# A change to a kernel

A Trainium2 kernel in Tile. Each change is traced through the code before it is run; then its result is given, and at the end why.

## The inputs

From the reference program:

~~~python
D_MODEL = 1024
BATCH = 1
SEQ = 1024
DEPTH = 1
CHUNK = 64
N_META = 16
Q_BLOCK = 128
EPS = 1e-6
NEG_INF = -1e30
ROPE_BASE = 10000.0
FOX_HEADS = 8
FOX_HEAD_DIM = D_MODEL // (2 * FOX_HEADS)
FOX_WIDTH = FOX_HEADS * FOX_HEAD_DIM
MLA_HEADS = 8
MLA_NOPE_DIM = 64
MLA_ROPE_DIM = 32
MLA_V_DIM = D_MODEL // (2 * MLA_HEADS)
MLA_Q_RANK = D_MODEL // 4
MLA_KV_RANK = D_MODEL // 8
MLA_QK_DIM = MLA_NOPE_DIM + MLA_ROPE_DIM
MLA_WIDTH = MLA_HEADS * MLA_V_DIM
D_MIX = FOX_WIDTH + MLA_WIDTH
IN_SPLITS = (FOX_WIDTH, FOX_WIDTH, FOX_WIDTH, FOX_HEADS, FOX_WIDTH,
             MLA_Q_RANK, MLA_KV_RANK, MLA_ROPE_DIM, MLA_WIDTH)
D_IN = sum(IN_SPLITS)
kernel_name = "hybrid_fox_mla_parallel_heads"
_drawn_inputs = setup_inputs
def setup_inputs(seed: int = 0) -> dict:
    key = jax.random.key(seed)
    ks = jax.random.split(key, 14)
    n = jax.random.normal
    f32 = jnp.float32
    return {
        "x": n(ks[0], (BATCH, SEQ, D_MODEL), f32),
        "meta": n(ks[1], (N_META, D_MODEL), f32),
        "norm_pre": 1.0 + 0.05 * n(ks[2], (DEPTH, D_MODEL), f32),
        "norm_post": 1.0 + 0.05 * n(ks[3], (DEPTH, D_MODEL), f32),
        "w_in": n(ks[4], (DEPTH, D_MODEL, D_IN), f32) * D_MODEL ** -0.5,
        "b_f": 2.0 + 0.5 * n(ks[5], (DEPTH, FOX_HEADS), f32),
        "q_norm": 1.0 + 0.05 * n(ks[6], (DEPTH, MLA_Q_RANK), f32),
        "w_uq": n(ks[7], (DEPTH, MLA_Q_RANK, MLA_HEADS * MLA_QK_DIM), f32) * MLA_Q_RANK ** -0.5,
        "kv_norm": 1.0 + 0.05 * n(ks[8], (DEPTH, MLA_KV_RANK), f32),
        "w_ukv": n(ks[9], (DEPTH, MLA_KV_RANK, MLA_HEADS * (MLA_NOPE_DIM + MLA_V_DIM)), f32) * MLA_KV_RANK ** -0.5,
        "w_out": n(ks[10], (DEPTH, D_MIX, D_MODEL), f32) * D_MIX ** -0.5,
    }
def setup_inputs(seed=0):
    import zlib
    import numpy as np
    out = dict(_drawn_inputs(seed))
    spreads = {}
    factors = {'q_norm': 5.054, 'kv_norm': 3.14}
    for name, (base, spread) in spreads.items():
        noise = np.random.default_rng([zlib.crc32(name.encode()), seed]).standard_normal(out[name].shape)
        drawn = base * np.exp(spread * noise) if base else spread * noise
        out[name] = __import__('jax').numpy.asarray(drawn.astype(out[name].dtype))
    for name, factor in factors.items():
        out[name] = (out[name] * factor).astype(out[name].dtype)
    return out
~~~

## The kernel

This version passes the check below.

~~~python
from collections import deque
from contextlib import ExitStack
import concourse.bass as bass
import concourse.tile as tile
from concourse import mybir
from concourse._compat import with_exitstack
from concourse.masks import make_identity
F32 = mybir.dt.float32
F32R = mybir.dt.float32r
BF16 = mybir.dt.bfloat16
F16 = mybir.dt.float16
I32 = mybir.dt.int32
AF = mybir.ActivationFunctionType
ALU = mybir.AluOpType
AX = mybir.AxisListType
PSUM = bass.MemoryType.PSUM
DRAM = bass.MemoryType.DRAM
P = 128
D = 1024
S = 1024
NM = 16
L = NM + S
NC = D // P
NT = S // P
H = 8
HD = 64
EPS = 1e-6
MASKED = -(2.0**100)
PSCALE = 32768.0
CHUNKS = ((0, 346), (346, 346), (692, 348))
XA = NM + S // 2
XCHUNKS = ((0, 264), (264, 264), (XA, 512))
HALVES = ((0, 512), (512, 512))
COL_FQ, COL_FK, COL_FV, COL_F, COL_FG = 0, 512, 1024, 1536, 1544
COL_CQ, COL_CKV, COL_KR, COL_MG = 2056, 2312, 2440, 2472
@with_exitstack
def hybrid_kernel(ctx, tc, x, meta, norm_pre, norm_post, w_in, b_f, q_norm, w_uq, kv_norm, w_ukv, w_out,
                  rope_nat, rope_q, out):
    nc = tc.nc
    V, A, G, T, SY = nc.vector, nc.scalar, nc.gpsimd, nc.tensor, nc.sync
    def pool(name, bufs=1, space=None, side=None):
        kw = {}
        if space is not None:
            kw["space"] = space
        if side is not None:
            kw["side"] = side
        st = ExitStack()
        return st.enter_context(tc.tile_pool(name=name, bufs=bufs, **kw)), st
    dram, dram_st = pool("dram", space=DRAM)
    ctx.enter_context(dram_st)
    lat_d = dram.tile([2, 4, P, L], F32, name="lat_d")
    vm_d = dram.tile([NT + 1, P, H, 2, HD], F16, name="vm_d")
    og_d = dram.tile([8, P, S], F32, name="og_d")
    mg_d = dram.tile([4, P, S], F32, name="mg_d")
    cum_d = dram.tile([2, H, L], F32, name="cum_d")
    y_d = dram.tile([6, P, D], F32, name="y_d")
    const, const_st = pool("const")
    ctx.enter_context(const_st)
    ident = const.tile([P, P], F32, name="ident")
    make_identity(nc, ident)
    ident16 = const.tile([P, P], BF16, name="ident16")
    V.tensor_copy(ident16, ident)
    tri = const.tile([P, P], BF16, name="tri")
    G.memset(tri, 0.0)
    G.affine_select(tri, tri, pattern=[[-1, P]], compare_op=ALU.is_ge, fill=MASKED, base=0, channel_multiplier=1)
    blk = const.tile([P, 64], BF16, name="blk")
    G.memset(blk, 0.0)
    G.memset(blk[0:64, :], MASKED)
    zo = const.tile([P, 2], F32, name="zo")
    G.memset(zo, 0.0)
    G.memset(zo[64:65, 1:2], 1.0)
    G.memset(zo[96:97, 1:2], 1.0)
    def fill(eng, t, p0, p1, n, k):
        (A.copy if eng is A else eng.tensor_copy)(t[p0:p1, 0:n], zo[p0:p1, k : k + 1].to_broadcast([p1 - p0, n]))
    eps_t = const.tile([P, 1], F32, name="eps_t")
    V.memset(eps_t, EPS)
    tiny = const.tile([P, 1], F32, name="tiny")
    G.memset(tiny, 1e-30)
    ones16 = const.tile([P, P], BF16, name="ones16")
    G.memset(ones16, 1.0)
    inv_f = const.tile([P, 4], F32, name="inv_f")
    inv_m = const.tile([P, 4], F32, name="inv_m")
    gcol = const.tile([P, NC], F32, name="gcol")
    gq = const.tile([P, 2], F32, name="gq")
    gkv = const.tile([P, 1], F32, name="gkv")
    bf = const.tile([P, H], F32, name="bf")
    warm = const.tile([P, 1], F32, name="warm")
    A.activation(warm, eps_t, AF.Sqrt)
    V_pool, V_st = pool("vp", side="left")
    ctx.enter_context(V_st)
    Vt = V_pool.tile([P, NT + 1, H + 1, 2, HD], F16, name="Vt")
    xb_pool, xb_st = pool("xb", side="right")
    ctx.enter_context(xb_st)
    xBh = xb_pool.tile([P, NC, S // 2], F32R, name="xBh")
    xBl = xb_pool.tile([P, NC, S // 2], F32R, name="xBl")
    fw, fw_st = pool("fw", bufs=2, side="right")
    ctx.enter_context(fw_st)
    xa_pool, xat_st = pool("xat", side="right")
    xAh = xa_pool.tile([P, NC, XA], F32R, name="xAh")
    xAl = xa_pool.tile([P, NC, XA], F32R, name="xAl")
    def xT(lo, c, c0, n):
        t, o = (((xAh, xAl), 0), ((xBh, xBl), XA))[c0 >= XA]
        return t[lo][:, c, c0 - o : c0 - o + n]
    def split(raw, hi, lo, hi_eng, lo_eng):
        if hi_eng is A:
            A.copy(hi, raw)
        else:
            hi_eng.tensor_copy(hi, raw)
        lo_eng.tensor_tensor(lo, raw, hi.bitcast(F32), ALU.subtract)
    def rsqrt_mean(pl, ss, n, tag):
        sd = pl.tile([P, n], F32, name="sd", tag=f"sd{tag}", bufs=2)
        A.activation(sd, ss, AF.Sqrt, bias=eps_t)
        r0 = pl.tile([P, n], F32, name="r0", tag=f"r0{tag}", bufs=2)
        V.reciprocal(r0, sd)
        v = pl.tile([P, n], F32, name="v", tag=f"v{tag}", bufs=2)
        V.tensor_scalar(v, ss, EPS, -0.5, ALU.add, ALU.mult)
        V.tensor_tensor(v, v, r0, ALU.mult)
        V.tensor_tensor(v, v, r0, ALU.mult)
        r = pl.tile([P, n], F32, name="r", tag=f"r{tag}", bufs=2)
        V.scalar_tensor_tensor(r, v, 1.5, r0, ALU.add, ALU.mult)
        return r
    a2, a2_st = pool("a2", side="left")
    a1, a1_st = pool("a1", side="left")
    xa, xa_st = pool("xa", side="right")
    xs, xs_st = pool("xs", bufs=2, side="right")
    ps_a, ps_a_st = pool("ps_a", bufs=4, space=PSUM)
    ps_t, ps_t_st = pool("ps_t", bufs=4, space=PSUM)
    xTmh = xa.tile([P, NC, P], F32R, name="xTmh")
    xTml = xa.tile([P, NC, P], F32R, name="xTml")
    rnat = xa.tile([P, NT + 1, 64], F32, name="rnat")
    fnat = xa.tile([P, NT + 1, H], F32, name="fnat")
    W1 = 424
    w1h = a1.tile([P, NC, W1], F32R, name="w1h")
    w1l = a1.tile([P, NC, W1], F32R, name="w1l")
    w2h = a2.tile([P, NC, 512], F32R, name="w2h")
    w2l = a2.tile([P, NC, 512], F32R, name="w2l")
    wv = w_in[0].rearrange("(c p) n -> p c n", p=P)
    gB = xa.tile([P, D], F32, name="gB")
    wkv = w_ukv[0].rearrange("p (h k d) -> p k h d", k=2, d=HD)
    wv_h = xa.tile([P, H, HD], F32R, name="wv_h")
    wv_l = xa.tile([P, H, HD], F32R, name="wv_l")
    scale_f = xa.tile([P, 512], BF16, name="scale_f")
    scale_m = xa.tile([P, 512], BF16, name="scale_m")
    def load_ukv(k, hi, lo, pl, tag):
        raw = pl.tile([P, 2, H, HD], F32, name="wkr", tag=tag, bufs=2)[:, 0]
        SY.dma_start(raw, wkv[:, k], allow_slow_non_contiguous=True)
        V.tensor_scalar(raw, raw, gkv, None, ALU.mult)
        split(raw, hi, lo, A, V)
        return raw
    xts = {}
    def load_x(t):
        if t < 4:
            xt = xs.tile([P, D], F32, name=f"xt{t}", tag="xt")
        else:
            xt = fw.tile([P, D], F32, name=f"xt{t}", tag="wr", bufs=2)
        if t == 0:
            G.memset(xt[0:96, :], 0.0)
            SY.dma_start(xt[96:112, :], meta)
            SY.dma_start(xt[112:128, :], meta)
        else:
            SY.dma_start(xt, x[0, (t - 1) * P : t * P, :])
        xts[t] = xt
    raws = deque()
    def load_w(k, cols):
        pl, tag = ((fw, "wr"), (xa, "wr2"))[k % 2]
        raw = pl.tile([P, 2, 512], F32, name="wraw", tag=tag, bufs=2)
        o = 0
        for c0, n in cols:
            SY.dma_start(raw[:, :, o : o + n], wv[:, 2 * (k % 4) : 2 * (k % 4) + 2, c0 : c0 + n],
                         allow_slow_non_contiguous=True)
            o += n
        raws.append(raw)
    def load_w1(k):
        load_w(k, ((COL_CQ, 416), (COL_F, 8)))
    def load_w2(k):
        load_w(k, ((COL_FV, 512),))
    def split_w1(k):
        raw = raws.popleft()
        split(raw[:, :, 0:W1], w1h[:, 2 * k : 2 * k + 2, :], w1l[:, 2 * k : 2 * k + 2, :], A, V)
    def split_w2(k):
        raw = raws.popleft()
        split(raw, w2h[:, 2 * k : 2 * k + 2, :], w2l[:, 2 * k : 2 * k + 2, :], V, G)
        for c in range(2 * k, 2 * k + 2):
            sq = xa.tile([P, 512], BF16, name="sq", tag="sq", bufs=2)
            A.activation(sq, raw[:, c - 2 * k, :], AF.Square, scale=gcol[:, c : c + 1])
            T.matmul(wsum, ones16, sq, start=c == 0, stop=c == NC - 1)
    def xh(t, c):
        return xTmh[:, c, :] if t == 0 else xT(0, c, NM + (t - 1) * P, P)
    def xl(t, c):
        return xTml[:, c, :] if t == 0 else xT(1, c, NM + (t - 1) * P, P)
    def natural_groups(pss, wh, wl, lo, n, c0=0, c1=NC):
        for c in range(c0, c1):
            for t, ps in pss:
                o = ps[:, lo : lo + n]
                T.matmul(o, xh(t, c), wh[:, c, lo : lo + n], start=c == 0, stop=False)
                T.matmul(o, xh(t, c), wl[:, c, lo : lo + n], start=False, stop=False)
                T.matmul(o, xl(t, c), wh[:, c, lo : lo + n], start=False, stop=c == NC - 1)
    def norm(t):
        xt = xts[t]
        junk = xa.tile([P, D], BF16, name="junk", tag="vs", bufs=2)
        ss = xs.tile([P, 1], F32, name="ss", tag="ssx", bufs=2)
        A.activation(junk, xt, AF.Square, scale=D**-0.5, accum_out=ss)
        r = rsqrt_mean(xs, ss, 1, "x")
        V.scalar_tensor_tensor(xt, xt, r, gB, ALU.mult, ALU.mult)
    def turn(t):
        xt = xts.pop(t)
        for g in range(2):
            pt = ps_t.tile([P, 4, P], F32, name="pt", tag="pt")
            for k in range(4):
                c = 4 * g + k
                T.transpose(pt[:, k, :], xt[:, c * P : (c + 1) * P], ident)
            sl = slice(4 * g, 4 * g + 4)
            if t == 0:
                split(pt, xTmh[:, sl, :], xTml[:, sl, :], A, V)
                split(pt[:, :, 112:128], xAh[:, sl, 0:NM], xAl[:, sl, 0:NM], A, V)
            else:
                split(pt, xT(0, sl, NM + (t - 1) * P, P), xT(1, sl, NM + (t - 1) * P, P), A, V)
    def split_v(src, scale, hi, lo):
        vs = xa.tile([P, H, HD], F32, name="vs", tag="vs", bufs=2)
        V.tensor_tensor(vs, src.rearrange("p (h d) -> p h d", d=HD), scale.rearrange("p (h d) -> p h d", d=HD), ALU.mult)
        A.copy(hi, vs)
        G.tensor_tensor(lo, vs, hi, ALU.subtract)
    def column_scales(ss, n, scale):
        b = xa.tile([P, 512], F32, name="bound", tag="vs", bufs=2)
        A.activation(b, ss, AF.Sqrt, scale=float(n), bias=tiny)
        bits = b.bitcast(I32)
        V.tensor_scalar(bits, bits, 0x7F800000, None, ALU.bitwise_and)
        V.tensor_scalar(bits, bits, -1.0, float(268 << 23), ALU.mult, ALU.add)
        V.tensor_copy(scale, b)
    def inverse_scales(scale, inv):
        pt = ps_t.tile([P, 4], F32, name="pinv", tag="pt")
        for k in range(4):
            T.matmul(pt[:, k : k + 1], scale[:, k * P : (k + 1) * P], ident16[:, 0:1], start=True, stop=True)
        V.tensor_scalar(inv.bitcast(I32), pt.bitcast(I32), -1.0, float(254 << 23), ALU.mult, ALU.add)
    def psa(name):
        return ps_a.tile([P, 512], F32, name=name, tag="psa")
    def latents(t):
        ps = psa("ps1")
        lo = 256 if t == 0 else 0
        natural_groups([(t, ps)], w1h, w1l, lo, W1 - lo)
        latents_out(t, ps)
    def latents_out(t, ps):
        nt = xs.tile([P, 448], F32, name="nt", tag="nt", bufs=1)
        junk = xa.tile([P, D], BF16, name="junk2", tag="vs", bufs=2)
        ss = xs.tile([P, 2], F32, name="ss2", tag="ss2", bufs=2)
        if t > 0:
            A.activation(junk[:, 0:256], ps[:, 0:256], AF.Square, scale=1.0 / 16.0, accum_out=ss[:, 0:1])
        else:
            V.memset(ss[:, 0:1], 1.0)
        A.activation(junk[:, 0:128], ps[:, 256:384], AF.Square, scale=P**-0.5, accum_out=ss[:, 1:2])
        r = rsqrt_mean(xs, ss, 2, "l")
        if t > 0:
            V.tensor_scalar(nt[:, 0:256], ps[:, 0:256], r[:, 0:1], 96.0**-0.5, ALU.mult, ALU.mult)
        V.tensor_scalar(nt[:, 256:384], ps[:, 256:384], r[:, 1:2], None, ALU.mult)
        kr = xs.tile([P, 40], F32, name="kr", tag="kr", bufs=2)
        V.tensor_copy(kr, ps[:, 384:424])
        t1 = xs.tile([P, 32], F32, name="t1", tag="t1", bufs=2)
        G.tensor_tensor(t1, kr[:, 0:32], rnat[:, t, 0:32], ALU.mult)
        t2 = xs.tile([P, 32], F32, name="t2", tag="t2", bufs=2)
        G.tensor_tensor(t2[:, 0:16], kr[:, 16:32], rnat[:, t, 32:48], ALU.mult)
        G.tensor_tensor(t2[:, 16:32], kr[:, 0:16], rnat[:, t, 48:64], ALU.mult)
        G.tensor_tensor(nt[:, 384:416], t1, t2, ALU.add)
        G.tensor_tensor(nt[:, 416:448], t1, t2, ALU.add)
        G.tensor_copy(fnat[:, t, :], kr[:, 32:40])
        nts[t] = nt
    nts, lts = {}, {}
    def latents_T(t):
        nt = nts.pop(t)
        b0 = 2 if t == 0 else 0
        pt = ps_t.tile([P, 4, P], F32, name="pl", tag="pt")
        for b, c0 in ((0, 0), (1, 128), (2, 256), (3, 320)):
            if b >= b0:
                T.transpose(pt[:, b, :], nt[:, c0 : c0 + P], ident)
        lat = xs.tile([P, 2, 4, P], F32R, name="lat", tag="lat", bufs=1)
        split(pt[:, b0:, :], lat[:, 0, b0:, :], lat[:, 1, b0:, :], A, V)
        if t == 0:
            for k in range(2):
                SY.dma_start(lat_d[k, 2:4, :, 0:NM].rearrange("b p k -> p b k"), lat[:, k, 2:4, 112:128].bitcast(F32))
        else:
            SY.dma_start(lat_d[:, :, :, NM + (t - 1) * P : NM + t * P].rearrange("h b p k -> p h b k"), lat.bitcast(F32))
        lts[t] = lat[:, 0, 2, :], lat[:, 1, 2, :]
    def latents_V(t):
        lh, ll = lts.pop(t)
        pv = ps_a.tile([P, 512], F32, name="pv", tag="psa")
        T.matmul(pv, lh, wv_h.rearrange("p h d -> p (h d)"), start=True, stop=False)
        T.matmul(pv, lh, wv_l.rearrange("p h d -> p (h d)"), start=False, stop=False)
        T.matmul(pv, ll, wv_h.rearrange("p h d -> p (h d)"), start=False, stop=True)
        vm = xs.tile([P, H, 2, HD], F16, name="vm", tag="vm", bufs=1)
        split_v(pv, scale_m, vm[:, :, 0, :], vm[:, :, 1, :])
        SY.dma_start(vm_d[t], vm)
    def values_out(t, ps):
        split_v(ps, scale_f, Vt[:, t, 1 : H + 1, 0, :], Vt[:, t, 1 : H + 1, 1, :])
    def values(t):
        ps = psa("ps2")
        natural_groups([(t, ps)], w2h, w2l, 0, 512)
        values_out(t, ps)
    load_x(1)
    SY.dma_start(gB, norm_pre[0:1, :].to_broadcast([P, D]))
    load_x(2)
    for k in range(4):
        load_w1(k)
    SY.dma_start(gcol, norm_pre[0].rearrange("(c p) -> p c", p=P), allow_slow_non_contiguous=True)
    for k in range(4):
        load_w2(k)
    norm(1)
    norm(2)
    split_w1(0)
    split_w1(1)
    turn(1)
    split_w1(2)
    turn(2)
    split_w1(3)
    load_x(0)
    load_x(3)
    SY.dma_start(gkv, kv_norm[0].rearrange("(c p) -> p c", p=P), allow_slow_non_contiguous=True)
    SY.dma_start(gq, q_norm[0].rearrange("(c p) -> p c", p=P), allow_slow_non_contiguous=True)
    SY.dma_start(bf, b_f[0:1, :].to_broadcast([P, H]))
    SY.dma_start(rnat, rope_nat.rearrange("t p c -> p t c"))
    l1, l2 = psa("l1"), psa("l2")
    natural_groups([(1, l1), (2, l2)], w1h, w1l, 0, W1)
    wsum = ps_t.tile([P, 512], F32, name="wsum", tag="pt")
    split_w2(0)
    latents_out(1, l1)
    split_w2(1)
    v1, v2 = psa("v1"), psa("v2")
    vgs = [(1, v1), (2, v2)]
    natural_groups(vgs, w2h, w2l, 0, 512, 0, 2)
    latents_T(1)
    latents_out(2, l2)
    split_w2(2)
    natural_groups(vgs, w2h, w2l, 0, 512, 2, 4)
    norm(0)
    split_w2(3)
    norm(3)
    natural_groups(vgs, w2h, w2l, 0, 512, 4, 6)
    latents_T(2)
    turn(0)
    load_x(4)
    natural_groups(vgs, w2h, w2l, 0, 512, 6, 8)
    column_scales(wsum, D, scale_f)
    values_out(1, v1)
    values_out(2, v2)
    wvr = load_ukv(1, wv_h, wv_l, fw, "wr")
    usq = xa.tile([P, 512], BF16, name="usq", tag="sq", bufs=2)
    A.activation(usq, wvr.rearrange("p h d -> p (h d)"), AF.Square)
    latents(0)
    usum = ps_t.tile([P, 512], F32, name="usum", tag="pt")
    T.matmul(usum, ones16, usq, start=True, stop=True)
    column_scales(usum, P, scale_m)
    turn(3)
    latents_V(1)
    latents_V(2)
    inverse_scales(scale_f, inv_f)
    inverse_scales(scale_m, inv_m)
    order = [1, 2, 0] + list(range(3, NT + 1))
    load_x(5)
    for k in range(3, NT + 1):
        t = order[k]
        if k + 1 <= NT:
            norm(t + 1)
        latents(t)
        if k + 3 <= NT:
            load_x(t + 3)
        latents_T(order[k - 1])
        values(order[k - 1])
        if k + 1 <= NT:
            turn(t + 1)
        latents_V(order[k - 1])
    latents_T(NT)
    values(NT)
    latents_V(NT)
    FN = [P, NT + 1, H]
    z = xa.tile(FN, F32, name="z")
    V.tensor_tensor(z, fnat, bf.unsqueeze(1).to_broadcast(FN), ALU.add)
    na = xa.tile(FN, F32, name="na")
    V.scalar_tensor_tensor(na, z, -1.0, z, ALU.mult, ALU.min)
    ee = xa.tile(FN, F32, name="ee")
    A.activation(ee, na, AF.Exp)
    uu = xa.tile(FN, F32, name="uu")
    V.tensor_scalar(uu, ee, 1.0, None, ALU.add)
    lu = xa.tile(FN, F32, name="lu")
    A.activation(lu, uu, AF.Ln)
    V.scalar_tensor_tensor(ee, uu, 1.0, ee, ALU.subtract, ALU.subtract)
    V.reciprocal(uu, uu)
    V.tensor_tensor(ee, ee, uu, ALU.mult)
    V.tensor_tensor(lu, lu, ee, ALU.subtract)
    V.scalar_tensor_tensor(lu, z, 0.0, lu, ALU.min, ALU.subtract)
    A.activation(warm, lu[:, 0, 0:1], AF.Exp)
    a1_st.close()
    pad, pad_st = pool("pad", side="left")
    pad.tile([P, 8 * L - NC * D + 64], F32, name="pad")
    cu, cu_st = pool("cu", side="left")
    zt = cu.tile([H, L], F32, name="zt")
    for g in range(3):
        pf = ps_t.tile([P, 4, P], F32, name="pf", tag="pt")
        tt = [t for t in range(4 * g, 4 * g + 4) if t <= NT]
        for k, t in enumerate(tt):
            T.transpose(pf[0:H, k, :], lu[:, t, :], ident)
        if g == 0:
            A.copy(zt[:, 0:NM], pf[0:H, 0, 112:128])
        k0 = 1 if g == 0 else 0
        n = len(tt) - k0
        c0 = NM + (tt[k0] - 1) * P
        A.copy(zt[:, c0 : c0 + n * P], pf[0:H, k0 : k0 + n, :])
    ncum = cu.tile([H, L], F32, name="ncum")
    ones = cu.tile([H, L], F32, name="ones")
    G.memset(ones, 1.0)
    V.tensor_tensor_scan(ncum, ones, zt, 0.0, ALU.mult, ALU.subtract)
    chi = cu.tile([H, L], F32R, name="chi")
    clo = cu.tile([H, L], F32R, name="clo")
    split(ncum, chi, clo, V, V)
    for k, src in enumerate((chi, clo)):
        SY.dma_start(cum_d[k], src.bitcast(F32))
    ps_t_st.close()
    ps_a_st.close()
    xs_st.close()
    xa_st.close()
    cu_st.close()
    pad_st.close()
    a2_st.close()
    stp, stp_st = pool("stp", side="left")
    ctx.enter_context(stp_st)
    at, at_st = pool("at", side="left")
    ctx.enter_context(at_st)
    ps_g, ps_g_st = pool("ps_g", bufs=2, space=PSUM)
    ps_s, ps_s_st = pool("ps_s", bufs=2, space=PSUM)
    ps_1, ps_1_st = pool("ps_1", bufs=1, space=PSUM)
    ps_o, ps_o_st = pool("ps_o", bufs=1, space=PSUM)
    for st in (ps_g_st, ps_s_st, ps_1_st, ps_o_st):
        ctx.enter_context(st)
    NBLK = 2 * (NT + 1) + 2
    STEPS = ((7, 0), (6, 1), (5, 2), (4, 3))
    ST = [[stp.tile([P, L], F32R, name=f"st{b}{k}") for k in range(4)] for b in range(2)]
    jobs = deque()
    agenda = {}
    now = [0]
    evacs = deque()
    credit = [0.0]
    def later(n, fn):
        agenda.setdefault(now[0] + n, []).append(fn)
    def add_job(head, cost, gen, prep=None):
        jobs.append([head, cost, gen, prep])
    def prep_jobs(n):
        for j in list(jobs)[:n]:
            if j[3] is not None:
                j[3]()
                j[3] = None
    def work(head, amount):
        credit[0] += amount
        while jobs and jobs[0][0] <= head and credit[0] > 0.0:
            prep_jobs(2)
            c = next(jobs[0][2], 0.0)
            if c is None:
                break
            if c == 0.0:
                jobs.popleft()
                prep_jobs(1)
            credit[0] -= c
    def evacuate():
        while evacs:
            evacs.popleft()()
    avs = ps_o.tile([P, 2, 2, HD], F32, name="avs")
    LAG = 3
    NPH = 3
    phs = [at.tile([P, NBLK * P], F16, name=f"ph{k}", tag=f"ph{k}", bufs=1) for k in range(NPH)]
    for ph in phs:
        G.memset(ph, 0.0)
    def scores(i, passes, mask, mask_w):
        W = NM + P * (i + 1)
        s3 = None
        if i < 3:
            sf = ps_1.tile([P, 512], F32, name="s1", tag="s1")
            pieces = [(sf[:, 112 : 112 + W], 0, W)]
        else:
            s2 = ps_s.tile([P, 2, 512], F32, name="s2", tag="s2")
            sf = s2.rearrange("p a b -> p (a b)")
            pieces = [(s2[:, 0, 112:512], 0, 400), (s2[:, 1, 0 : min(512, W - 400)], 400, min(512, W - 400))]
        if i == NT - 1:
            s3 = ps_g.tile([P, 512], F32, name="s3", tag="g")
            pieces.append((s3[:, 0:P], 912, P))
        for pi, (o, k0, w) in enumerate(pieces):
            last = pi == len(pieces) - 1
            for q, (sta, mov) in enumerate(passes):
                T.matmul(o, sta[:, i * P : (i + 1) * P], mov[:, k0 : k0 + w],
                         start=q == 0, stop=q == len(passes) - 1 and not last)
            if last:
                T.matmul(o[:, w - mask_w : w], ident16, mask, start=False, stop=True)
        return sf, s3
    def peaks(i, sf, s3):
        W = NM + P * (i + 1)
        nb = at.tile([P, 2], F32, name="nb", tag="nb", bufs=4)
        if s3 is None:
            V.tensor_reduce(nb[:, 0:1], sf[:, 112 : 112 + W], AX.X, ALU.max, negate=True)
        else:
            V.tensor_reduce(nb[:, 0:1], sf[:, 112:1024], AX.X, ALU.max, negate=True)
            V.tensor_reduce(nb[:, 1:2], s3[:, 0:P], AX.X, ALU.max, negate=True)
            V.tensor_tensor(nb[:, 0:1], nb[:, 0:1], nb[:, 1:2], ALU.min)
        return nb
    def exponentials(i, sf, s3, nb, pr, sums):
        W = NM + P * (i + 1)
        if s3 is None:
            A.activation(pr, sf[:, 112 : 112 + W], AF.Exp, bias=nb[:, 0:1], accum_out=sums[:, i : i + 1])
        else:
            A.activation(pr[:, 0:912], sf[:, 112:1024], AF.Exp, bias=nb[:, 0:1], accum_out=sums[:, i : i + 1])
            A.activation(pr[:, 912:L], s3[:, 0:P], AF.Exp, bias=nb[:, 0:1], accum_out=sums[:, NT : NT + 1])
    def high(i, pr, ph):
        W = NM + P * (i + 1)
        A.activation(ph[:, 112 : 112 + W], pr, AF.Copy, scale=PSCALE)
    def low(i, pr, ph):
        n = i + 1
        W = NM + P * n
        V.scalar_tensor_tensor(ph[:, P + P * n : P + 2 * P * n], pr[:, NM:W], PSCALE, ph[:, P : P + P * n],
                               ALU.mult, ALU.subtract)
        V.scalar_tensor_tensor(ph[:, 96:112], pr[:, 0:NM], PSCALE, ph[:, 112:128], ALU.mult, ALU.subtract)
    def weighted(av, i, pT, vh):
        n = i + 1
        avf = av.rearrange("p t d -> p (t d)")
        for j in range(n + 1):
            p0 = 96 if j == 0 else 0
            T.matmul(avf, pT[p0:P, j, :], Vt[p0:P, j, vh].rearrange("p t d -> p (t d)"), start=j == 0, stop=False)
        for j in range(1, n + 1):
            T.matmul(avf[:, 0:HD], pT[:, n + j, :], Vt[:, j, vh, 0], start=False, stop=j == n)
    def head_end(onat, hh, sums):
        V.tensor_tensor(sums[:, NT - 1 : NT], sums[:, NT - 1 : NT], sums[:, NT : NT + 1], ALU.add)
        rs = at.tile([P, NT], F32, name="rs", tag="rs", bufs=2)
        V.reciprocal(rs, sums[:, 0:NT])
        V.tensor_scalar(rs, rs, 0.5 / PSCALE, None, ALU.mult)
        o = onat[:, :, hh * HD : (hh + 1) * HD]
        G.tensor_tensor(o, o, rs.unsqueeze(2).to_broadcast([P, NT, HD]), ALU.mult)
    def pair_end(onat, gate, inv, pr_i, dst=None):
        for z in range(2):
            ps = ps_g.tile([P, 512], F32, name="pso", tag="g")
            for k in range(4):
                T.transpose(ps[:, k * P : (k + 1) * P], onat[:, 4 * z + k, :], ident)
            og = at.tile([P, 512], F32, name="og", tag="og", bufs=2)
            V.scalar_tensor_tensor(og, ps, inv, gate[:, z * 512 : (z + 1) * 512], ALU.mult, ALU.mult)
            if dst is None:
                later(1, lambda og=og, z=z: SY.dma_start(og_d[pr_i][:, z * 512 : (z + 1) * 512], og))
            else:
                split(og, dst[0][:, z * 512 : (z + 1) * 512], dst[1][:, z * 512 : (z + 1) * 512], A, V)
    steps = {}
    def step(first):
        now[0] += 1
        n = now[0]
        if first is not None:
            (ia, ib), passes, mask, mask_w, sums = first[0:5]
            sc = [scores(i, passes, mask, mask_w) for i in (ia, ib)]
            nbs = [peaks(i, *x) for i, x in zip((ia, ib), sc)]
            wa, wb = NM + P * (ia + 1), NM + P * (ib + 1)
            pr = at.tile([P, wa + wb], F32, name="pr", tag="pr", bufs=2)
            prs = pr[:, 0:wa], pr[:, wa : wa + wb]
            for i, x, nb, p in zip((ia, ib), sc, nbs, prs):
                exponentials(i, *x, nb, p, sums)
            b0 = (1 + 2 * (ia + 1)) * P
            ph = phs[n % NPH]
            steps[n] = dict(t=(ia, ib), pr=prs, ph=ph, phs=(ph, ph[:, b0:]), b0=b0 // P, rest=first[5:])
        evacuate()
        prev = steps.get(n - 1)
        if prev is not None:
            for i, p, h in zip(prev["t"], prev["pr"], prev["phs"]):
                low(i, p, h)
            prev["pT"] = at.tile([P, NBLK, P], F16, name="pT", tag="pT", bufs=3)
            SY.dma_start_transpose(prev["pT"], prev["ph"])
        if first is not None:
            for i, p, h in zip((ia, ib), prs, steps[n]["phs"]):
                high(i, p, h)
        for fn in agenda.pop(n, ()):
            fn()
        old = steps.pop(n - LAG, None)
        if old is not None:
            (ia, ib), o, pT = old["t"], old["b0"], old["pT"]
            vh, onat, hh, after = old["rest"]
            weighted(avs[:, 1], ia, pT[:, 0:o, :], vh)
            weighted(avs[:, 0], ib, pT[:, o:, :], vh)
            V.tensor_reduce(onat[:, ib : ia + 1 : ia - ib, hh * HD : (hh + 1) * HD], avs.rearrange("p i t d -> p i d t"),
                            AX.X, ALU.add)
            if after is not None:
                after()
    def run_head(head, vh, hh, passes, mask, mask_w, onat, after):
        sums = at.tile([P, NT + 1], F32, name="sums", tag="sums", bufs=2)
        def end():
            head_end(onat, hh, sums)
            if after is not None:
                later(1, after)
        total = sum(j[1] for j in jobs if j[0] == head)
        for k, tiles in enumerate(STEPS):
            step((tiles, passes, mask, mask_w, sums, vh, onat, hh, end if k == len(STEPS) - 1 else None))
            work(head, total / len(STEPS))
        credit[0] = 1e9
        work(head, 0.0)
        credit[0] = 0.0
        evacuate()
        assert not jobs or jobs[0][0] > head
    wvw = w_in[0].rearrange("(c p) n -> p c n", p=P)
    def load_w(segs, w):
        raw = fw.tile([P, NC, P], F32, name="wr", tag="wr", bufs=2)
        o = 0
        for c0, n in segs:
            SY.dma_start(raw[:, :, o : o + n], wvw[:, :, c0 : c0 + n], allow_slow_non_contiguous=True)
            o += n
        def fn():
            hi = fw.tile([P, NC, P], F32R, name="wh", tag="wh")
            lo = fw.tile([P, NC, P], F32R, name="wl", tag="wl")
            split(raw, hi, lo, A, G)
            w.extend((hi, lo))
        later(1, fn)
    def chan_group(ps, w, c0, n):
        while not w:
            yield None
        hi, lo = w
        for c in range(NC):
            T.matmul(ps[:, 0:n], hi[:, c, :], xT(0, c, c0, n), start=c == 0, stop=False)
            T.matmul(ps[:, 0:n], hi[:, c, :], xT(1, c, c0, n), start=False, stop=False)
            T.matmul(ps[:, 0:n], lo[:, c, :], xT(0, c, c0, n), start=False, stop=c == NC - 1)
            if c % 2 == 1:
                yield n / 400.0
    lp, lp_st = pool("lp", side="left")
    ck = [lp.tile([P, L], F32R, name=f"ck{k}") for k in range(2)]
    def load_latent(dst, k, b, p0=0):
        SY.dma_start(dst.bitcast(F32), lat_d[k, b, p0:P, L - dst.shape[1] :])
    for b in range(2):
        QS, KS, Q2, K2 = ST[b]
        fill((A, V)[b], Q2, 64, 128, L, 1)
        fill((A, V)[b], K2, 64, 128, L, 0)
    def fox_proj(h):
        QS, KS, Q2, K2 = ST[h % 2]
        w = []
        def prep():
            load_w(((COL_FQ + h * HD, HD), (COL_FK + h * HD, HD)), w)
        def gen():
            for k in range(2):
                SY.dma_start(K2[64 + 32 * k : 65 + 32 * k, :].bitcast(F32), cum_d[k][h : h + 1, :])
            for c0, n in XCHUNKS:
                ps = ps_g.tile([P, 512], F32, name="psq", tag="g")
                yield from chan_group(ps, w, c0, n)
                q0 = max(c0, NM)
                qs = slice(q0 - NM, c0 + n - NM)
                pq = ps[0:64, q0 - c0 : n]
                pk = ps[64:128, 0:n]
                ks = slice(c0, c0 + n)
                A.activation(QS[0:64, qs], pq, AF.Copy, scale=0.125)
                A.activation(Q2[0:64, qs], pq, AF.Copy, scale=0.125)
                A.copy(KS[0:64, ks], pk)
                A.copy(KS[64:128, ks], pk)
                def evac(pq=pq, pk=pk, qs=qs, ks=ks):
                    V.scalar_tensor_tensor(QS[64:128, qs], pq, 0.125, QS[0:64, qs].bitcast(F32), ALU.mult, ALU.subtract)
                    V.tensor_tensor(K2[0:64, ks], pk, KS[0:64, ks].bitcast(F32), ALU.subtract)
                evacs.append(evac)
        return 10.4, gen(), prep
    onat = None
    gates = {}
    gw = {}
    def gate_job(kind, p4, zs):
        if (kind, p4) not in gw or kind == "m":
            gw[kind, p4] = w = []
            prep = lambda: load_w((((COL_FG, COL_MG)[kind == "m"] + p4 * P, P),), w)
        else:
            w, prep = gw[kind, p4], None
        def gen():
            for z in zs:
                ps = ps_g.tile([P, 512], F32, name="psg", tag="g")
                yield from chan_group(ps, w, NM + 512 * z, 512)
                e = at.tile([P, 512], F32, name="ge", tag="ge", bufs=1)
                A.activation(e, ps, AF.Tanh, scale=0.5)
                if kind == "f":
                    if z == 0:
                        gates[p4] = at.tile([P, S], F32, name="gate", tag="gate", bufs=2)
                    def evac(e=e, ps=ps, z=z):
                        V.scalar_tensor_tensor(gates[p4][:, 512 * z : 512 * z + 512], e, 1.0, ps, ALU.add, ALU.mult)
                else:
                    def evac(e=e, ps=ps, z=z):
                        V.scalar_tensor_tensor(e, e, 1.0, ps, ALU.add, ALU.mult)
                        later(1, lambda: SY.dma_start(mg_d[p4][:, 512 * z : 512 * z + 512], e))
                evacs.append(evac)
        return 5.15 * len(zs), gen(), prep
    GATES = ((("f", 0, (0, 1)),), (("m", 0, (0,)), ("m", 1, (0,))), (("f", 1, (0, 1)),), (("m", 2, (0,)), ("m", 3, (0,))),
             (("f", 2, (0, 1)),), (("f", 3, (0,)),), (("f", 3, (1,)),))
    def fox_jobs(h):
        js = [fox_proj(h + 1)] + [gate_job(*g) for g in GATES[h]]
        if h == H - 2:
            js.reverse()
        for j in js:
            add_job(h, *j)
    add_job(-1, *fox_proj(0))
    fox_jobs(0)
    prep_jobs(1)
    for fn in agenda.pop(1):
        fn()
    credit[0] = 1e9
    work(-1, 0.0)
    credit[0] = 0.0
    evacuate()
    with tc.manual_schedule(engines={mybir.EngineType.PE}):
        for h in range(H - 1):
            pr_i, hh = divmod(h, 2)
            if h == H - 3:
                for k in range(2):
                    load_latent(ck[k], k, 2)
            if hh == 0:
                onat = at.tile([P, NT, P], F32, name="onat", tag="onat", bufs=1)
            if h < H - 2:
                fox_jobs(h + 1)
            QS, KS, Q2, K2 = ST[h % 2]
            run_head(h, h + 1, hh, ((QS, KS), (Q2, K2)), tri, P, onat,
                     (lambda o=onat, p=pr_i: pair_end(o, gates[p], inv_f[:, p : p + 1], p)) if hh else None)
        xat_st.close()
        mp, mp_st = pool("mp", side="right")
        cqh = mp.tile([P, 2, S], F32R, name="cqh")
        cql = mp.tile([P, 2, S], F32R, name="cql")
        rq_t = mp.tile([P, S], F32, name="rq_t")
        KS3 = [(ST[0][2], ST[0][3]), (mp.tile([P, L], F32R, name="kh2"), mp.tile([P, L], F32R, name="kl2")),
               (ST[1][2], ST[1][3])]
        KSET = (0, 1, 2, 0, 1, 2, 1, 0)
        wk_h = mp.tile([P, H, HD], F32R, name="wk_h")
        wk_l = mp.tile([P, H, HD], F32R, name="wk_l")
        def load_values(t0, t1):
            for t in range(t0, t1):
                SY.dma_start(Vt[:, t, 0:H], vm_d[t])
        wqv = w_uq[0].rearrange("(c p) (h e) -> p c h e", p=P, e=96)
        def mla_q(h):
            QH, QL = ST[h % 2][0:2]
            w = []
            def prep():
                raw = mp.tile([P, 2, P], F32, name="wqr", tag="wqr", bufs=1)
                SY.dma_start(raw[:, :, 0:96], wqv[:, :, h, :], allow_slow_non_contiguous=True)
                SY.dma_start(raw[:, :, 96:112], wqv[:, :, h, 80:96], allow_slow_non_contiguous=True)
                SY.dma_start(raw[:, :, 112:128], wqv[:, :, h, 64:80], allow_slow_non_contiguous=True)
                def fn():
                    hi = mp.tile([P, 2, P], F32R, name="wqh", tag="wqh", bufs=2)
                    lo = mp.tile([P, 2, P], F32R, name="wql", tag="wql", bufs=2)
                    for c in range(2):
                        G.tensor_scalar(raw[:, c, :], raw[:, c, :], gq[:, c : c + 1], None, ALU.mult)
                    split(raw, hi, lo, G, G)
                    w.extend((hi, lo))
                later(1, fn)
            def gen():
                while not w:
                    yield None
                hi, lo = w
                for c0, n in HALVES:
                    ps = ps_g.tile([P, 512], F32, name="psq", tag="g")
                    for c in range(2):
                        T.matmul(ps, hi[:, c, :], cqh[:, c, c0 : c0 + n], start=c == 0, stop=False)
                        T.matmul(ps, hi[:, c, :], cql[:, c, c0 : c0 + n], start=False, stop=False)
                        T.matmul(ps, lo[:, c, :], cqh[:, c, c0 : c0 + n], start=False, stop=c == 1)
                    yield 1.3
                    def evac(ps=ps, c0=c0, n=n):
                        qt = mp.tile([P, 512], F32, name="qt", tag="qt", bufs=1)
                        V.tensor_tensor(qt, ps, rq_t[:, c0 : c0 + n], ALU.mult)
                        split(qt, QH[:, c0 : c0 + n], QL[:, c0 : c0 + n], A, G)
                    evacs.append(evac)
            return 2.6, gen(), prep
        def mla_k(pair):
            def gen():
                for c0, n in CHUNKS:
                    ps = ps_g.tile([P, 512], F32, name="psk", tag="g")
                    hi = wk_h[:, 2 * pair : 2 * pair + 2, :].rearrange("p h d -> p (h d)")
                    lo = wk_l[:, 2 * pair : 2 * pair + 2, :].rearrange("p h d -> p (h d)")
                    T.matmul(ps[:, 0:n], hi, ck[0][:, c0 : c0 + n], start=True, stop=False)
                    T.matmul(ps[:, 0:n], hi, ck[1][:, c0 : c0 + n], start=False, stop=False)
                    T.matmul(ps[:, 0:n], lo, ck[0][:, c0 : c0 + n], start=False, stop=True)
                    yield 0.45
                    def evac(ps=ps, c0=c0, n=n):
                        for b in range(2):
                            kh, kl = KS3[KSET[2 * pair + b]]
                            split(ps[64 * b : 64 * b + 64, 0:n], kh[0:64, c0 : c0 + n], kl[0:64, c0 : c0 + n], A, V)
                    evacs.append(evac)
            return 1.35, gen(), None
        wo_v = w_out[0].rearrange("(c p) n -> p c n", p=P)
        def load_wo(c, hl):
            raw = fw.tile([P, 2, 512], F32, name="wor", tag="wr", bufs=2)
            SY.dma_start(raw, wo_v[:, c, :].rearrange("p (z n) -> p z n", z=2))
            def fn():
                hi, lo = (t[:, 2 * (c % 4) : 2 * (c % 4) + 2, :] for t in hl)
                split(raw, hi, lo, A, G)
                for z in range(2):
                    wos[c, z] = hi[:, z, :], lo[:, z, :]
            later(1, fn)
        def load_og(t, c0, n):
            raw = fw.tile([P, NC, P], F32, name="ogr", tag="wr", bufs=2)
            SY.dma_start(raw[:, 0:n, :], og_d[c0 : c0 + n, :, t * P : (t + 1) * P].rearrange("c p k -> p c k"))
            ogs[t] = {}
            def fn():
                hi = fw.tile([P, NC, P], F32R, name="ogh", tag="wh", bufs=2)
                lo = fw.tile([P, NC, P], F32R, name="ogl", tag="wl", bufs=2)
                split(raw[:, 0:n, :], hi[:, 0:n, :], lo[:, 0:n, :], A, G)
                ogs[t].update({c0 + c: (hi[:, c, :], lo[:, c, :]) for c in range(n)})
            return fn
        def out_group(ps, og, z, c0, c1, first, last):
            for c in range(c0, c1):
                (hi, lo), (wh, wl) = og[c], wos[c, z]
                T.matmul(ps, hi, wh, start=c == first, stop=False)
                T.matmul(ps, hi, wl, start=False, stop=False)
                T.matmul(ps, lo, wh, start=False, stop=c == last)
        wos = {}
        ogs = {}
        late = {}
        NE = 4
        def early_out(t, z):
            def gen():
                while not ogs.get(t) or (NE - 1, z) not in wos:
                    yield None
                ps = ps_g.tile([P, 512], F32, name="psy", tag="g")
                out_group(ps, ogs[t], z, 0, NE, 0, NE - 1)
                yield 2.56
                if t >= 6:
                    if z == 0:
                        late[t] = fin.tile([P, D], F32, name=f"late{t}")
                    A.copy(late[t][:, z * 512 : (z + 1) * 512], ps)
                else:
                    ys = at.tile([P, 512], F32, name="ys", tag="ys", bufs=1)
                    A.copy(ys, ps)
                    later(1, lambda: SY.dma_start(y_d[t][:, z * 512 : (z + 1) * 512], ys))
            return 2.56, gen(), (lambda: later(1, load_og(t, 0, NE))) if z == 0 else None
        raw_k = fw.tile([P, 2, H, HD], F32, name="wkr", tag="wr", bufs=2)[:, 0]
        SY.dma_start(raw_k, wkv[:, 0], allow_slow_non_contiguous=True)
        for c in range(2):
            for k in range(2):
                load_latent((cqh, cql)[k][:, c, :], k, c)
        SY.dma_start(rq_t, rope_q)
        def split_wk():
            V.tensor_scalar(raw_k, raw_k, gkv, None, ALU.mult)
            split(raw_k, wk_h, wk_l, A, V)
        later(1, split_wk)
        def load_rope(s):
            for k in range(2):
                load_latent(KS3[s][k][64:P, :], k, 3, 64)
        for s in range(2):
            later(2 + s, lambda s=s: load_rope(s))
        for k in range(3):
            later(4 + k, lambda k=k: load_values(3 * k, 3 * k + 3))
        for j in (gate_job("m", 0, (1,)), mla_k(0), mla_q(0), gate_job("m", 1, (1,))):
            add_job(H - 1, *j)
        for j in (mla_q(1), gate_job("m", 2, (1,)), gate_job("m", 3, (1,))):
            add_job(H, *j)
        QS, KS, Q2, K2 = ST[1]
        run_head(H - 1, H, 1, ((QS, KS), (Q2, K2)), tri, P, onat, lambda o=onat: pair_end(o, gates[3], inv_f[:, 3:4], 3))
        load_rope(2)
        ojobs = deque((t, z) for t in range(NT) for z in range(2))
        NJOBS = (0, 1, 2, 2, 2, 2, 3, 4)
        og7 = ST[0][0], ST[0][1]
        for h in range(H):
            p4, hh = divmod(h, 2)
            if hh == 0:
                onat = at.tile([P, NT, P], F32, name="onatm", tag="onat", bufs=1)
                gate = at.tile([P, S], F32, name="gatem", tag="gate", bufs=2)
                SY.dma_start(gate, mg_d[p4])
                gates[4 + p4] = gate
            if h == 1:
                for c in range(4):
                    later(1 + c // 2, lambda c=c: load_wo(c, (xBh, xBl)))
            if h == H - 1:
                lp_st.close()
                mp_st.close()
                fin, fin_st = pool("fin", side="right")
                ctx.enter_context(fin_st)
                wo2 = fin.tile([P, NC, 512], F32R, name="wo2h"), fin.tile([P, NC, 512], F32R, name="wo2l")
                for c in range(4, 8):
                    later(c // 2 - 1, lambda c=c: load_wo(c, wo2))
            g = h + 1
            if g < H:
                if g < H - 1:
                    add_job(H + g, *mla_q(g + 1))
                if g % 2 == 1 and g < H - 1:
                    add_job(H + g, *mla_k(g // 2 + 1))
                for k in range(NJOBS[g]):
                    add_job(H + g, *early_out(*ojobs.popleft()))
            QH, QL = ST[h % 2][0:2]
            KH, KL = KS3[KSET[h]]
            last = (lambda o=onat, p=4 + p4: pair_end(o, gates[p], inv_m[:, p - 4 : p - 3], p, og7 if p == 7 else None)) if hh else None
            run_head(H + h, h, hh, ((QH, KH), (QL, KH), (QH, KL)), blk, 64, onat, last)
    tl, tl_st = pool("tl", side="left")
    ctx.enter_context(tl_st)
    gpost = fin.tile([P, D], F32, name="gpost")
    SY.dma_start(gpost, norm_post[0:1, :].to_broadcast([P, D]))
    rows = {}
    slots = deque([(tl, "row", 2)] * 2 + [(at, "gate", 2)] + [(at, "pr", 2)] * 2
                  + [(at, f"ph{k}", 1) for k in range(NPH)] + [(at, "pT", 3)] * 3 + [(at, "onat", 1)] + [(tl, "row", 2)] * 2)
    def row(name):
        pl, tag, bufs = slots.popleft()
        w = {"row": D, "gate": S, "onat": D, "pr": 2 * NM + 9 * P}.get(tag, NBLK * P // 2)
        return pl.tile([P, w], F32, name=name, tag=tag, bufs=bufs)[:, 0:D]
    def load_rows(t):
        if t < 6:
            y1 = row("y1")
            SY.dma_start(y1, y_d[t])
        else:
            y1 = late[t]
        xr = row("xr")
        SY.dma_start(xr, x[0, t * P : (t + 1) * P, :])
        rows[t] = y1, xr
    def load_late(t):
        load_og(t, NE, 7 - NE)()
        ogs[t][7] = og7[0][:, t * P : (t + 1) * P], og7[1][:, t * P : (t + 1) * P]
        if t == order[-1]:
            pss[t] = [ps_g.tile([P, 512], F32, name="psf", tag="g") for _ in range(2)]
        else:
            ps = ps_s.tile([P, 2, 512], F32, name="psf", tag="s2")
            pss[t] = ps[:, 0, :], ps[:, 1, :], ps.rearrange("p a b -> p (a b)")
    def products(t, c0, c1):
        for z in range(2):
            out_group(pss[t][z], ogs[t], z, max(c0, NE), c1, NE, 7)
    def final(t, last):
        y1, xr = rows.pop(t)
        nh = 2 if last else 1
        w = D // nh
        ss = tl.tile([P, 2], F32, name="ssm", tag="ssm", bufs=2)
        for k in range(nh):
            sl = slice(k * w, (k + 1) * w)
            V.tensor_tensor(y1[:, sl], pss[t][k if last else 2], y1[:, sl], ALU.add)
            junk = at.tile([P, D], BF16, name="junkm", tag="ge", bufs=1)
            A.activation(junk[:, sl], y1[:, sl], AF.Square, scale=D**-0.5, accum_out=ss[:, k : k + 1])
        if nh == 2:
            V.tensor_tensor(ss[:, 0:1], ss[:, 0:1], ss[:, 1:2], ALU.add)
        r = rsqrt_mean(tl, ss[:, 0:1], 1, "y")
        for k in range(nh):
            sl = slice(k * w, (k + 1) * w)
            V.scalar_tensor_tensor(y1[:, sl], y1[:, sl], r, gpost[:, sl], ALU.mult, ALU.mult)
            (V if last else G).tensor_tensor(y1[:, sl], y1[:, sl], xr[:, sl], ALU.add)
            SY.dma_start(out[0, t * P : (t + 1) * P, sl], y1[:, sl])
    A.activation(warm, eps_t, AF.Sqrt)
    pss = {}
    order = (0, 1, 6, 7, 2, 3, 4, 5)
    for t in order[:2]:
        load_late(t)
    for t in order[:5]:
        load_rows(t)
    step(None)
    products(order[0], 0, 7)
    step(None)
    products(order[1], 0, 7)
    step(None)
    step(None)
    for k, t in enumerate(order):
        products(t, 7 if k < 2 else 0, 8)
        final(t, t == order[-1])
        if k + 2 < NT:
            load_late(order[k + 2])
        if k + 5 < NT:
            load_rows(order[k + 5])
_INS = ['x', 'meta', 'norm_pre', 'norm_post', 'w_in', 'b_f', 'q_norm', 'w_uq', 'kv_norm', 'w_ukv', 'w_out']
def _rope_tables():
    import numpy as np
    pos = np.arange(L, dtype=np.float32)
    inv = (10000.0 ** (-np.arange(0, 32, 2, dtype=np.float64) / 32.0)).astype(np.float32)
    ang = (pos[:, None] * inv[None, :]).astype(np.float64)
    c, s = np.cos(ang).astype(np.float32), np.sin(ang).astype(np.float32)
    nat = np.concatenate([c, c, -s, s], axis=1)
    first = np.zeros((P, 64), np.float32)
    first[96:112] = nat[:NM]
    first[112:128] = nat[:NM]
    nat = np.concatenate([first[None], nat[NM:].reshape(NT, P, 64)], axis=0)
    ct, st = c[NM:].T, s[NM:].T
    q = np.concatenate([np.ones((64, S), np.float32), ct, ct, -st, st], axis=0)
    return np.ascontiguousarray(nat), np.ascontiguousarray(q)
def kernel(**inputs):
    import numpy as _np
    import concourse.bacc as _bacc
    from concourse.bass_utils import run_bass_kernel_spmd as _run
    nc = _bacc.Bacc("TRN2", target_bir_lowering=False, num_devices=1, dynamic_dma_scratch_size=512)
    arrays, args = {}, []
    nat, q = _rope_tables()
    for name, a in [(n, inputs[n]) for n in _INS] + [("rope_nat", nat), ("rope_q", q)]:
        a = _np.ascontiguousarray(a)
        arrays[f"in_{name}"] = a
        args.append(nc.dram_tensor(f"in_{name}", a.shape, mybir.dt.from_np(a.dtype), kind="ExternalInput").ap())
    o = nc.dram_tensor("out_0", (1, S, D), F32, kind="ExternalOutput").ap()
    with tile.TileContext(nc) as tc:
        hybrid_kernel(tc, *args, o)
    r = _run(nc, [arrays], core_ids=[0])
    return r.results[0]["out_0"]
~~~

## The check

Each version is built for the chip and then run in the instruction-level simulator with its race detector on. The run must end, and the outputs must be finite and agree with the reference within bounds. A version can fail by a data race, a semaphore race, a deadlock, NaN or inf, wrong values, a read of memory that it has not written, or a refusal by the build. The simulator fills memory that was never written with NaN and refuses most reads of bytes that still belong to an earlier tile. Tile gives a tile its slot at its first write; tiles of one tag take their slots in the order in which the code first writes them, while other ready work may be reordered; a deadlock over slots is found when the kernel is built.

## Change 1, to the kernel above

~~~diff
--- before.py
+++ after.py
@@ -690,7 +690,7 @@
     work(-1, 0.0)
     credit[0] = 0.0
     evacuate()
-    with tc.manual_schedule(engines={mybir.EngineType.PE}):
+    with tc.manual_schedule(engines={mybir.EngineType.PE, mybir.EngineType.Activation, mybir.EngineType.DVE}):
         for h in range(H - 1):
             pr_i, hh = divmod(h, 2)
             if h == H - 3:
~~~

### Trace

1. The diff has one hunk. `tc.manual_schedule(engines={PE})` becomes `{PE, Activation, DVE}`. No buffer, bank, tag, shape or index changes. By indentation the block runs from the head loop `for h in range(H - 1)` through `run_head(H - 1, ...)` and the last MLA head, and ends before `tl, tl_st = pool("tl", ...)`. Inside it, ScalarE and VectorE now keep the order in which the code issues, as TensorE already did. Sync and GpSimd remain free.

2. A fixed order can only hurt where an instruction waits for something issued later in the code on a held engine. Data dependencies point backwards, so the candidates are slots: a tile whose first write comes before the last reader of the tile it displaces. Deferred readers are collected in `evacs`. In `step` the order is `scores` (PE), `peaks` (DVE), `exponentials` (ACT), and only then `evacuate()`. A closure appended by `work` after step n is therefore issued on DVE after the peaks of step n+1.

3. The suspect is tag "g" of `ps_g`, `bufs=2`. It is shared by `psq`, `psg`, `psk`, `psy`, `pso`, `s3` and, after the block, `psf`. The question is whether one `work` call can start a third "g" tile while the first still waits for its deferred reader. If so, PE stops at the third tile. The next scores are behind it on PE, the peaks wait for the scores, and the evacuation is behind the peaks on DVE.

4. First trip, head 0. The total is 10.4 + 10.3 = 20.7, so 5.175 a step. Chunk 0 of `fox_proj(1)` yields 4 x 0.66 = 2.64, leaving 2.535. The next resume appends evac 0 and starts chunk 1, whose four yields leave -0.105. Two "g" tiles exist and no third. After step 2 has evacuated chunk 0, credit is 5.07; chunk 2 takes the freed slot and ends at -0.05. These trips close.

5. The `s3` tile of step (7, 0) also uses "g". `run_head` ends with `work(head, 0.0)` and then `evacuate()`, with no scores between, so the pending readers are issued before the next head's `s3`. At that drain, PE may wait for a DVE evacuation, but that evacuation does not wait for later PE work. This closes.

6. The "ge" tag with `bufs=1` has the same form: a second Tanh on ACT may wait for the evac of the first. The intervening peaks need PE, not the ACT instruction behind that Tanh, so this alone need not close a cycle.

7. Middle trip, head 7. Its jobs are added after the head loop: `gate_job("m", 0, (1,))`, `mla_k(0)`, `mla_q(0)`, `gate_job("m", 1, (1,))`. The total is 5.15 + 1.35 + 2.6 + 5.15 = 14.25, so 3.5625 a step. In the work after its first step, `prep_jobs(2)` calls `load_w`, whose split is put off by `later(1, fn)`. Thus `w` is empty, `chan_group` yields None and `work` breaks, keeping 3.5625.

8. The second step runs the split. Work then has 7.125. The gate's psg (tile A) takes four yields of 512/400 = 1.28, leaving 2.005. The resume issues Tanh, appends evac A and finishes; the job is popped at no cost. `mla_k(0)` starts psk chunk 0 (tile B), leaving 1.555. Its resume appends evac B and starts psk chunk 1 (tile C) while credit is positive.

9. Tile C is first written by `T.matmul(ps[:, 0:n], hi, ck[0]..., start=True, stop=False)`. Both slots are A and B. A is still to be read by `V.scalar_tensor_tensor(e, e, 1.0, ps, ALU.add, ALU.mult)` in evac A; B by the splits in evac B. Neither has been issued. Next in code is step 3 with tiles (5, 2): its score matmuls follow C on PE, its `tensor_reduce` peaks precede evac A on DVE.

10. The cycle is C waits for evac A; evac A follows the peaks on DVE; the peaks wait for scores; the scores follow C on PE. With DVE free, evac A could pass the peaks, since A and its Tanh result are ready. The new set removes that freedom. No data are changed, so no wrong value or race comes first.

11. The counts in steps 7 and 8 are fixed by the Python code and do not depend on timing. The slot cycle is met at schedule time, in the build. The forecast is a deadlock over the "g" slots.

Verdict before the run: it deadlocks (chance of passing: 4 in 100).

### Result

The version deadlocked.

~~~text
DeadlockException: Deadlock detected!
Tile xr_6961 (needed by I-6962, InstDMACopy from kernel.py::890) is waiting for a slot of tag 'ph0' of pool 'at' (bufs=1); all of that tag's slots are held by ph0_1504.
Tile xr_6965 (needed by I-6966, InstDMACopy from kernel.py::890) is waiting for a slot of tag 'ph2' of pool 'at' (bufs=1); all of that tag's slots are held by ph2_1506.
Tile wr_2169 (needed by I-2170, InstDMACopy from kernel.py::599) is waiting for a slot of tag 'wr' (without tag= or offset=, a tile's tag is its name) of pool 'fw' (bufs=2); all of that tag's slots are held by wr_1806, wr_1973.
Tile psg_1837 (needed by I-1838, InstMatmult from kernel.py::612) is waiting for a slot of tag 'g' of pool 'ps_g' (bufs=2); all of that tag's slots are held by psg_1809, psq_1750.
If the tiles on a line above must be live at the same time, raise bufs= for their tag or give some of them another tag.
  line 968, in kernel: with tile.TileContext(nc) as tc:
~~~

## Trying a fix

The message puts `psg_1837` behind `psg_1809` and `psq_1750`, both of tag `g`. This is head 0, before the trace's head 7. After three steps credit granted is 15.525; `fox_proj(1)` and gate z=0 cost 10.4 + 5.12 = 15.52. The 0.005 left resumes the gate and starts z=1 in the same `work` call that finished `psq_1750`. That tile's `evac` still sits in `evacs`, issued on DVE only after step 4's `peaks`, whose scores follow I-1838 on PE. Holding DVE closed this cycle. The `wr`, `ph0` and `ph2` lines likely follow from it. A repair must issue pending evacuations before a third `g` tile starts. Draining in `work` at every resume does so for `psq`, `psg` and `psk` at all heads, and also puts them ahead of later inline ACT work.

~~~diff
--- before.py
+++ after.py
@@ -449,4 +449,5 @@
         credit[0] += amount
         while jobs and jobs[0][0] <= head and credit[0] > 0.0:
+            evacuate()
             prep_jobs(2)
             c = next(jobs[0][2], 0.0)
~~~

One resume appends at most one evacuation and starts at most one tile, so when a third `g` tile begins, the reader of the first is already issued; head 7 is covered too. Evacuations write no buffer that the current head's scores read, so values should hold. The risk is another slot wait hidden so far: `ge` and `ys` have one buffer and are freed by DMAs put off with `later`, yet Sync is free and those DMAs need only earlier work. Passing is likely. Chance of passing: 85 in 100.

The patched version passed the check.

The pass confirms that the evacuations' place in the issue order was the fault; the patched version was not run on a chip. The patch cures it, keeps the three held engines and gives up part of the deferral: readers drained inside `work` now precede the next peaks. "A repair must issue pending evacuations before a third `g` tile starts" is too strong: by the code, issuing them ahead of the next peaks would also open this cycle; that was not run. The try's remark that `ge` is freed by a DMA put off with `later` holds for the "m" gates only; for an "f" gate the evacuation itself is the last reader.

## Why change 1 failed

The rule, from the code and the message, is that an engine under `manual_schedule` keeps issue order and a slot frees only after its tile's last reader. Allocating a third tile before the first one's reader is issued is harmless while that reader needs only work ahead of the third tile and may pass other work on its engine. In the kernel before the change DVE was not held, so a ready evacuation could go before the peaks.

On a chip. The build stops while the instructions are being ordered, so no program exists and nothing reaches a chip.

The trace in hindsight. Steps 9 and 10 decided it: a third `g` tile ahead of two evacuations queued behind the next peaks. Both hold, as does step 3's question.

Step 4 stopped a trip early. Its -0.05 is right, but the next work call of head 0 reaches the third tile. The head 7 instance of steps 7 to 9 recounts correctly (3.5625, 7.125, 2.005, 1.555), but it comes later and the message does not name it. The message does not name step 6's "ge", and the passing run does not test that order, since the patch issues the first gate's evacuation before the second Tanh.

To carry over. When more engines are put under manual order, run the credit loop of every trip in every head, down to small positive remainders. Count how many tiles of a tag are started, against its slots, while deferred readers are still queued behind work that follows those tiles on another held engine.
